# A change to a kernel

A Trainium2 kernel in raw Bass. Each change is traced through the code before it is run; then its result is given, and at the end why.

## The inputs

From the reference program:

~~~python
D_MODEL = 1024
BATCH = 1
SEQ = 512
DEPTH = 2
CTX_LEN = 256
GRID_W = 64
N_MOD = 9
ATTN_WIDTH = 512
CONV_WIDTH = 256
FOURIER_WIDTH = 256
MIX_WIDTH = ATTN_WIDTH + CONV_WIDTH + FOURIER_WIDTH
N_HEADS = 4
HEAD_DIM = 64
V_DIM = 2 * HEAD_DIM
QK_WIDTH = N_HEADS * 2 * HEAD_DIM
V_WIDTH = N_HEADS * V_DIM
ATTN_IN = 2 * QK_WIDTH + V_WIDTH
CONV_IN = 2 * CONV_WIDTH
IN_WIDTH = ATTN_IN + CONV_IN + FOURIER_WIDTH
CONV_K = 31
FOURIER_GROUPS = 4
FOURIER_GDIM = FOURIER_WIDTH // FOURIER_GROUPS
D_FF = 2816
ROPE_BASE = 10000.0
ROT_AXIS = HEAD_DIM // 2
Q_BLOCK = 128
EPS = 1e-6
kernel_name = "hybrid_diffattn_conformer_fnet_macaron_dit"
~~~

The reference program's inputs, by name, type and shape:

~~~text
x: float32 [1, 512, 1024]
c: float32 [1, 1024]
ctx: float32 [1, 256, 1024]
c_ctx: float32 [1024]
w_ada: float32 [2, 1024, 9216]
b_ada: float32 [2, 9216]
g_ffn1: float32 [2, 1024]
g_mix: float32 [2, 1024]
g_ffn2: float32 [2, 1024]
w_ffn1_gate: float32 [2, 1024, 2816]
w_ffn1_up: float32 [2, 1024, 2816]
w_ffn1_down: float32 [2, 2816, 1024]
w_ffn2_gate: float32 [2, 1024, 2816]
w_ffn2_up: float32 [2, 1024, 2816]
w_ffn2_down: float32 [2, 2816, 1024]
w_in: float32 [2, 1024, 2304]
lambda_q1: float32 [2, 64]
lambda_k1: float32 [2, 64]
lambda_q2: float32 [2, 64]
lambda_k2: float32 [2, 64]
g_subln: float32 [2, 128]
w_dw: float32 [2, 31, 256]
b_dw: float32 [2, 256]
g_conv_ln: float32 [2, 256]
b_conv_ln: float32 [2, 256]
w_pw: float32 [2, 256, 256]
b_pw: float32 [2, 256]
w_fourier: float32 [2, 256, 256]
b_fourier: float32 [2, 256]
w_out: float32 [2, 1024, 1024]
g_final: float32 [1024]
~~~

## The kernel

This version passes the check below. Parts that the changes do not touch are left out, as marked.

~~~python
import math
from contextlib import ExitStack
import numpy as np
import concourse.bass as bass
from concourse import mybir
DEPTH = 2
D = 1024
LAT, CTX = 512, 256
TOK = LAT + CTX
KD = D // 128
FF = 2816
GW = 256
NG = FF // GW
HEADS = 4
# ... lines 15 to 22 left out
RING = 3
TILE = 2048
LINE = HALF + LAT + HALF + CTX + HALF
BOTH = ((0, LAT), (LAT, CTX))
# ... lines 27 to 29 left out
ROW = {}
# ... lines 31 to 33 left out
    ROW[_name] = (_at, _n)
    _at += _n
# ... lines 36 to 41 stand in the diff
def segs_of(norm):
    return ONLY_LAT if norm >= 5 else BOTH
def seg_order(q):
    return (1, 0) if len(segs_of(q)) == 2 else (0,)
# ... lines 46 to 53 left out
def mix_segs(l):
    return BOTH if l < DEPTH - 1 else ONLY_LAT
def units_of(l):
    return [(h, s, t) for h in range(HEADS) for s in range(len(mix_segs(l))) for t in range(mix_segs(l)[s][1] // 128)]
class Plan:
    def __init__(self):
        self.n = 0
        self.bank = 0
        self.uses = [0] * 8
        self.slots = {}
        self.tiles = []
        self.raw = {}
        self.split = {}
# ... lines 67 to 70 left out
    def slot(self, key, bank=None):
        if bank is None:
            bank = self.bank
            self.bank = (bank + 1) % 8
        self.slots[key] = (self.n, bank, self.uses[bank])
        self.n += 1
        self.uses[bank] += 1
    def tile(self, key, split=True):
        self.raw[key] = len(self.tiles)
        self.tiles.append(key)
        if split:
            self.split[key] = self.nsplit
# ... lines 83 to 103 stand in the diff
    def ffn(self, f):
        ns = len(segs_of((0, 2, 3, 5)[f]))
        after = (1, 3, 4, 6)[f]
        def gate_up(g):
            if g == 0 and ns == 2:
                slots = [(w, f, g, c, s) for s in (1, 0) for c in range(2) for w in "gu"]
            else:
# ... lines 111 to 116 stand in the diff
            for j in range(KD):
                for s in range(ns):
                    self.slot(("d", f, g, j, s))
# ... lines 120 to 129 stand in the diff
            self.tile(("D", f, g - 1))
            gate_up(g)
            down(g - 1)
        self.tile(("D", f, NG - 1))
        for s in seg_order(after - 1 if ns == 2 else 5):
            for j in range(KD):
                self.slot(("d", f, NG - 1, j, s))
                if s == 0 and j == 3 and ns == 2:
                    self.slot(("stat", after, 1))
        self.used(("D", f, NG - 1), ("d", f, NG - 1, KD - 1, 0))
        self.slot(("stat", after, 0))
    def mix(self, l):
        ms = mix_segs(l)
        for v in range(2):
            self.tile(("V", l, v))
# ... lines 145 to 150 left out
        for c in range(2):
            self.tile(("conv", l, c))
# ... lines 153 to 155 left out
            self.used(("conv", l, c), ("conva", l, c, len(ms) - 1))
        self.tile(("four", l))
        nt = sum(n for _, n in ms) // 128
# ... lines 159 to 165 stand in the diff
                    for s in range(len(ss)):
                        self.slot((w, l, 2 * v + c, s))
                self.used((w, l, v), (w, l, 2 * v + 1, len(ss) - 1))
# ... lines 169 to 208 left out
        self.bank = 0
# ... lines 210 to 212 left out
        for v in range(4):
            self.tile(("out", l, v))
# ... lines 215 to 223 stand in the diff
            self.slot(("vec", i))
# ... lines 225 to 231 stand in the diff
            self.ffn(2 * l + 1)
# ... lines 233 to 238 stand in the diff
    plan = Plan()
    ctx = ExitStack()
    with ctx:
        used = [0]
        used[0] = (nc.sbuf_base + 31) // 32 * 32
        def at(name, shape, dt, offset):
            return nc.alloc_sbuf_tensor_at(name, shape, dt, offset=offset, align_bytes=4)
# ... lines 246 to 251 left out
        h_hi = sb("h_hi", [128, KD, TOK], R)
        h_lo_at = used[0]
        h_lo = sb("h_lo", [128, KD, TOK], R)
        raw = [sb(f"raw{i}", [128, TILE]) for i in range(RING)]
        w_hi = [sb(f"w_hi{i}", [128, TILE], R) for i in range(RING)]
        w_lo = [sb(f"w_lo{i}", [128, TILE], R) for i in range(RING)]
# ... lines 258 to 262 left out
        vcol = sb("vcol", [128, DEPTH, NROW])
        wdw = sb("wdw", [128, DEPTH, TAPS, 2])
        ccol = sb("ccol", [128, 3, KD])
        mod = sb("mod", [128, DEPTH, 72, 2])
        amul = sb("amul", [128, DEPTH, 3, KD, 2])
        gate = sb("gate", [128, DEPTH, 3, KD, 2])
# ... lines 269 to 275 left out
        M = (used[0] + 31) // 32 * 32
        S3 = 4 * TOK
# ... lines 278 to 280 left out
        prod = at("prod", [128, 2, TOK], F, M + 10 * S3)
        sq = at("sq", [128, 2, TOK], F, M + 12 * S3)
        std = at("std", [128, TOK], F, M + 2 * S3)
# ... lines 284 to 300 stand in the diff
        xN = at("xN", [128, TOK // 128, CONVW], F, M + 12 * S3)
        yline = at("yline", [128, 2, LINE], F, M + 14 * S3)
        acc_at = M + 14 * S3 + 4 * 2 * LINE
# ... lines 304 to 319 left out
        ps = ctx.enter_context(nc.psum_tensor("ps", [128, 8, 512], F))
        pflat = ps[:].rearrange("p b n -> p (b n)")
        def sem(name):
            return ctx.enter_context(nc.semaphore(name))
        products = sem("products")
        bank_free = [sem(f"bank_free{b}") for b in range(8)]
        raw_landed = [sem(f"raw_landed{i}") for i in range(RING)]
        w_hi_done = sem("w_hi_done")
        w_split = sem("w_split")
# ... lines 329 to 335 left out
        cpad_ready = sem("cpad_ready")
# ... lines 337 to 358 left out
        mix_ready = sem("mix_ready")
# ... lines 360 to 364 left out
        pad_zeroed = sem("pad_zeroed")
        block = ctx.enter_context(nc.Block())
        def lin(value, key, g, it):
# ... lines 368 to 370 left out
            step = value(key(g + 2)) - v
# ... lines 372 to 376 left out
        def wait_products(eng, key, g=None, it=None):
            eng.wait_ge(products, number(key) if g is None else lin(number, key, g, it))
        def wait_bank(pe, key, g=None, it=None):
            k0 = key if g is None else key(g)
            use = plan.slots[k0][2]
            if use or it is not None:
                pe.wait_ge(bank_free[plan.slots[k0][1]], use if g is None else lin(lambda k: plan.slots[k][2], key, g, it))
        def wait_freed(eng, key, g=None, it=None):
            k0 = key if g is None else key(g)
            eng.wait_ge(bank_free[plan.slots[k0][1]], freed(key) if g is None else lin(freed, key, g, it))
        def bank_of(key):
            return plan.slots[key][1]
        def pt(key, n=512):
            return ps[:, plan.slots[key][1], 0:n]
        def raw_of(key):
            return raw[plan.raw[key] % RING]
        arrived, total = {}, [0] * RING
        for key in plan.tiles:
            total[plan.raw[key] % RING] += 16 * {"conv": 2, "W": 4}.get(key[0], 1)
            arrived[key] = total[plan.raw[key] % RING]
        def wait_landed(eng, key, g=None, it=None):
# ... lines 398 to 402 left out
        split_keys = [k for k in plan.tiles if k in plan.split]
# ... lines 404 to 415 left out
        def load_sizes(key):
            dst = raw_of(key)
            k = key[0]
            if k == "ada":
                _, l, b, half = key
# ... lines 421 to 453 left out
        def _(sp):
# ... lines 455 to 485 left out
            def in_loop(f, k, g, it):
                key = (k, f, g)
                old, later = plan.tiles[plan.raw[key] - RING], plan.tiles[plan.raw[(k, f, g + 2)] - RING]
                was, step = plan.split[old] + 1, plan.split[later] - plan.split[old]
# ... lines 490 to 492 left out
            def side(f, g, quarters, it=None):
# ... lines 494 to 497 left out
                for q in quarters:
# ... lines 499 to 506 left out
                    sp.dma_start(side_raw[q % 2][:], src.rearrange("(k p) n -> p k n", p=128)).then_inc(side_landed[q % 2], 16)
            order = list(plan.tiles)
            i = 0
            while i < len(order):
# ... lines 511 to 521 left out
                    continue
                load(key)
# ... lines 524 to 532 stand in the diff
                    f, g = key[1], key[2]
                    side(f, g, (2, 3))
                    side(f, g + 1, (0, 1))
            for t in range(LAT // 128):
                wait_freed(sp, ("xout", t, 1))
                sp.dma_start(a["out"][0, 128 * t:128 * t + 128, :], onat[:, t % 2, :]).then_inc(out_landed[t % 2], 16)
            for i in range(2):
                sp.wait_ge(out_landed[i], 16 * (LAT // 128 // 2))
        @block.gpsimd
# ... lines 542 to 549 stand in the diff
                    pool.wait_ge(sq_done, sqcount(q, s, j))
                    if j > 1:
# ... lines 552 to 554 left out
        mm = nc.tensor.matmul
        def mm3(out, wh, wl, xh, xl, start, stop):
            mm(out, wh, xh, start=start, stop=False)
            mm(out, wh, xl, start=False, stop=False)
            return mm(out, wl, xh, start=False, stop=stop)
# ... lines 560 to 563 left out
        def _(pe):
            def wait_h(q, j, s):
                pe.wait_ge(h_ready, hcount(q, j, s))
            def wait_split(key, g=None, it=None):
                pe.wait_ge(w_split, (plan.split[key] + 1) if g is None else lin(lambda k: plan.split[k] + 1, key, g, it))
            def stat(q, s):
                o, n = BOTH[s]
# ... lines 571 to 583 stand in the diff
                            wait_landed(pe, key + (k // 4,))
                        q = k % 4
                        src = raw_of(key + (k // 4,))[:].rearrange("p (k n) -> p k n", k=4)
                        last = mm(ps[32 * q:32 * q + 32, bank_of(key), :], cpad[:, k, :], src[:, q, :],
                                  start=(k < 4), stop=(k >= 4), skip_group_check=True)
                        if k == 3:
# ... lines 590 to 603 stand in the diff
                q = NORM_OF[f]
                ss = segs_of(q)
                def gate_up(g, it=None):
                    for c in range(2):
                        for w in "gu":
# ... lines 609 to 612 left out
                            wh, wl = wk((w.upper(), f, g), KD)
                            for k in range(KD):
                                for s, (o, n) in enumerate(ss):
# ... lines 616 to 618 left out
                                    if k == KD - 1:
                                        last.then_inc(products, 1)
                def gate_up_first():
                    wait_split(("U", f, 0))
                    for s in seg_order(q):
                        o, n = ss[s]
                        for cs_ in ((0, 1),) if s == 1 else ((0,), (1,)):
                            for c in cs_:
# ... lines 627 to 632 stand in the diff
                                        wh, wl = wk((w.upper(), f, 0), KD)
                                        last = mm3(pt((w, f, 0, c, s), n), wh[:, k, 128 * c:128 * c + 128],
                                                   wl[:, k, 128 * c:128 * c + 128], h_hi[:, k, o:o + n],
# ... lines 636 to 641 stand in the diff
                    pe.wait_ge(hid_ready, n0 if it is None else it * 4 + n0)
                    wh, wl = wk(("D", f, g), 2)
                    for j in range(KD):
                        for s, (o, n) in enumerate(ss):
# ... lines 646 to 650 left out
                            last.then_inc(products, 1)
# ... lines 652 to 675 left out
                g, after = NG - 1, (1, 3, 4, 6)[f]
                wait_split(("D", f, g))
                pe.wait_ge(hid_ready, 2 * NG * f + 2 * g + 2)
                wh, wl = wk(("D", f, g), 2)
                for s in seg_order(q):
                    o, n = ss[s]
                    for j in range(KD):
                        key = ("d", f, g, j, s)
                        wait_bank(pe, key)
                        for c in range(2):
                            last = mm3(pt(key, n), wh[:, c, 128 * j:128 * j + 128], wl[:, c, 128 * j:128 * j + 128],
                                       hid_hi[:, g % 2, c, o:o + n], hid_lo[:, g % 2, c, o:o + n], c == 0, c == 1)
# ... lines 688 to 694 stand in the diff
                for slot, _, _ in outs:
                    wait_bank(pe, slot)
                for k in range(KD):
                    for slot, col, (o, n) in outs:
                        last = mm3(pt(slot, n), wh[:, k, col:col + 128], wl[:, k, col:col + 128],
                                   h_hi[:, k, o:o + n], h_lo[:, k, o:o + n], k == 0, k == KD - 1)
                        if k == KD - 1:
                            last.then_inc(products, 1)
            def rows(key, slots, q=None):
                wait_split(key)
                wh, wl = wk(key, KD)
                for t, slot in slots:
# ... lines 707 to 712 stand in the diff
                                   wh[:, k, :], wl[:, k, :], k == 0, k == KD - 1)
                        if k == KD - 1:
                            last.then_inc(products, 1)
            def mix(l):
                ms = mix_segs(l)
                ns = len(ms)
                q = 3 * l + 1
                for ts in ((4, 5), (0, 1, 2, 3)):
                    for v in range(2):
                        rows(("V", l, v), [(t, ("V", l, v, t)) for t in ts], q)
                for c in range(2):
# ... lines 724 to 730 stand in the diff
                fourier(l)
                conv_tail(l)
                attention(l)
                for h in range(HEADS):
                    for s, (o, n) in enumerate(ms):
                        key = ("hn", l, h, s)
                        wait_bank(pe, key)
                        pe.wait_ge(hsq_done, HEADS * sum(len(mix_segs(x)) for x in range(l)) + h * ns + s + 1)
                        mm(pt(key, n), ones[:], hsq[:, h, o:o + n], start=True, stop=True).then_inc(products, 1)
                order = (6, 7, 4, 5, 0, 1, 2, 3)
                for v, s in out_order(l):
                    key = ("out", l, v)
                    wait_split(key)
# ... lines 744 to 766 stand in the diff
                wait_landed(pe, ("C", l))
                wait_landed(pe, ("S", l))
                wait_landed(pe, ("W", l))
                wait_freed(pe, ("X", l, sum(n for _, n in ms) // 128 - 1))
                wait_freed(pe, ("X", l, sum(n for _, n in ms) // 128 - 2))
# ... lines 772 to 800 left out
            def conv_tail(l):
                ms = mix_segs(l)
                small = raw_of(("W", l))[:].rearrange("p (i k n) -> p i k n", i=4, k=2)
                ns = len(ms)
# ... lines 805 to 829 left out
            def attention(l):
# ... lines 831 to 836 left out
                for i in range(len(us) + 3):
# ... lines 838 to 868 left out
                    if 0 <= i - 3 < len(us):
# ... lines 870 to 880 left out
                        if t == ms[s][1] // 128 - 1:
                            last.then_inc(products, 1)
# ... lines 883 to 886 left out
            for i, n in enumerate((NROW, NROW, 2 * 2 * TAPS, 3 * KD)):
                nc.tensor.transpose(ps[:, bank_of(("vec", i)), 0:n], vstage[0:n, i, :], ident[0:n, 0:n]).then_inc(products, 1)
            pe.wait_ge(x_landed, 16 * (TOK // 128))
            for s, (o, n) in enumerate(BOTH):
                for j in range(KD):
                    key = ("xin", s, j)
                    wait_bank(pe, key)
                    for t in range(n // 128):
                        last = nc.tensor.transpose(ps[:, bank_of(key), 128 * t:128 * t + 128],
# ... lines 896 to 902 stand in the diff
                ffn(2 * l + 1)
            pe.wait_ge(y_done, KD)
            for t in range(LAT // 128):
                for half in range(2):
# ... lines 907 to 911 left out
                    last.then_inc(products, 1)
        act_fn = nc.scalar.activation
# ... lines 914 to 918 left out
        def _(act):
            steps = [0]
            def split(key, g=None, it=None):
                k0 = key if g is None else key(g)
                wait_landed(act, key, g, it)
                s = plan.split[k0]
                if s >= RING:
                    old = plan.lastuse[split_keys[s - RING]]
                    if g is None:
                        wait_products(act, old)
                    else:
                        step = number(plan.lastuse[split_keys[plan.split[key(g + 2)] - RING]]) - number(old)
                        act.wait_ge(products, number(old) if it is None else it * step + number(old))
                act_fn(w_hi[s % RING][:], raw_of(k0)[:], ACT.Copy).then_inc(w_hi_done, 1)
# ... lines 933 to 939 left out
            def root(q, s):
                o, n = BOTH[s]
                key = ("stat", q, s)
                wait_products(act, key)
                act_fn(std[:, o:o + n], pt(key, n), ACT.Sqrt, bias=epsc[:], scale=1.0 / D).then_inc(bank_free[bank_of(key)], 1)
            def high(q, s, js=range(KD)):
                o, n = BOTH[s]
                for j in js:
# ... lines 948 to 969 stand in the diff
                def hidden(g, it=None):
                    for c in range(2):
                        for s, (o, n) in enumerate(ss):
                            wait_products(act, lambda x: ("g", f, x, c, s), g, it)
                            act_fn(sil[:, c, o:o + n], pt(("g", f, g, c, s), n), ACT.Silu)\
                                .then_inc(bank_free[bank_of(("g", f, g, c, s))], 1)
                        wait_freed(act, lambda x: ("u", f, x, c, len(ss) - 1), g, it)
                        last_o = ss[-1][0] + ss[-1][1]
                        act_fn(hid_hi[:, g % 2, c, 0:last_o], prod[:, c, 0:last_o], ACT.Copy).then_inc(hid_hi_done, 1)
# ... lines 979 to 1015 left out
            def mix(l):
                ms = mix_segs(l)
                ns = len(ms)
# ... lines 1019 to 1025 stand in the diff
                    for v in range(2):
                        for t in ts:
                            copy(("V", l, v, t), vN[:, t, 256 * v:256 * v + 256], 256)
                        if t == 3:
                            split(next(rest))
                for c in range(2):
                    for s, (o, n) in enumerate(ms):
# ... lines 1033 to 1035 left out
                        act_fn(yline[:, c, at0:at0 + n], pt(key, n), ACT.Sigmoid).then_inc(bank_free[bank_of(key)], 1)
                    split(next(rest))
                for t in range(sum(n for _, n in ms) // 128):
# ... lines 1039 to 1050 stand in the diff
                            copy(("Z", l, j, w, s), zT[:, j, i, o:o + n], n)
                for j in range(2):
                    for s, (o, n) in enumerate(ms):
                        copy(("F", l, j, s), fT[:, j, o:o + n], n)
                def biased(kind, name, chunk0):
                    for p in range(2):
                        for s, (o, n) in enumerate(ms):
                            key = (kind, l, p, s)
                            wait_products(act, key)
                            col = ROW[name][0] + p
                            act_fn(h_hi[:, chunk0 + p, o:o + n], pt(key, n), ACT.Identity,
                                   bias=vcol[:, l, col:col + 1], scale=1.0).then_inc(mix_hi_done, 1)
# ... lines 1063 to 1140 left out
                    square(q, 1, j)
                split(("G", 2 * l + 1, 0))
# ... lines 1143 to 1153 stand in the diff
            for i, (n, dst) in enumerate(((NROW, vcol[:, 0, :]), (NROW, vcol[:, 1, :]),
                                          (4 * TAPS, wdw[:].rearrange("p l t c -> p (l t c)")),
                                          (3 * KD, ccol[:].rearrange("p i k -> p (i k)")))):
                wait_products(act, ("vec", i))
                act_fn(dst, ps[:, bank_of(("vec", i)), 0:n], ACT.Copy).then_inc(bank_free[bank_of(("vec", i))], 1)
            act.wait_ge(pool_const, 2)
# ... lines 1160 to 1170 stand in the diff
                ffn(2 * l + 1, [("G", 2 * l + 2, 0), ("U", 2 * l + 2, 0)] if l < DEPTH - 1 else [])
            for t in range(LAT // 128):
                if t >= 2:
                    act.wait_ge(out_landed[t % 2], 16 * (t // 2))
                for half in range(2):
                    key = ("xout", t, half)
                    wait_products(act, key)
                    act_fn(onat[:, t % 2, 512 * half:512 * half + 512], pt(key), ACT.Copy)\
                        .then_inc(bank_free[bank_of(key)], 1)
        dve_ = nc.vector
        tt, stt = dve_.tensor_tensor, dve_.scalar_tensor_tensor
        @block.vector
        def _(dve):
            steps = [0]
            def step(ins):
                ins.then_inc(dve_step, 1)
                steps[0] += 1
                return steps[0]
            def settle(back=0):
                if steps[0] - back > 0:
                    dve.wait_ge(dve_step, steps[0] - back)
# ... lines 1192 to 1197 stand in the diff
                o, n = BOTH[s]
                wait_freed(dve, ("stat", q, s))
                step(dve_.reciprocal(rstd[:, o:o + n], std[:, o:o + n]))
                settle()
            def scaled(q, s, js=range(KD)):
                o, n = BOTH[s]
                for j in js:
                    if j >= 2:
                        dve.wait_ge(h_ready, hcount(q, j - 2, s))
                    stt(out=tn[:, j % 2, o:o + n], in0=xT[:, j, o:o + n], scalar=amul[:, q // 3, q % 3, j, s:s + 1],
                        in1=rstd[:, o:o + n], op0=ALU.mult, op1=ALU.mult).then_inc(t_done, 1)
                    if j:
                        low(q, s, j - 1)
                    if j == KD - 1:
                        low(q, s, j)
            def low(q, s, j):
                o, n = BOTH[s]
# ... lines 1215 to 1233 stand in the diff
                g0 = ROW[("g_ffn1", "g_mix", "g_ffn2")[i]][0]
# ... lines 1235 to 1244 stand in the diff
                    if g not in SIDE_GROUPS[f]:
                        return
# ... lines 1247 to 1249 left out
                    for q in quarters:
                        landed = 16 * (2 * n + q // 2 + 1)
                        dve.wait_ge(side_landed[q % 2], landed if it is None else it * 64 + landed)
# ... lines 1253 to 1295 left out
                def add(g, js, it=None):
# ... lines 1297 to 1337 left out
                add(NG - 2, range(0, 4))
                split(("D", f, NG - 1))
# ... lines 1340 to 1347 stand in the diff
                        add_one(j, 0)
                    over_rms(q, 0)
                    for j in range(KD):
                        stt(out=xT[:, j, 0:LAT], in0=xT[:, j, 0:LAT], scalar=ccol[:, 2, j:j + 1], in1=rstd[:, 0:LAT],
                            op0=ALU.mult, op1=ALU.mult).then_inc(y_done, 1)
                    return
                for j in range(KD):
                    add_one(j, 1)
                for j in range(4):
# ... lines 1357 to 1363 stand in the diff
                    scaled(q, 1, (j - 4,))
                scaled(q, 1, range(4, KD))
                over_rms(q, 0)
                scaled(q, 0)
            def mix(l):
# ... lines 1369 to 1379 stand in the diff
                for c in range(2):
                    for s, (o, n) in enumerate(ms):
# ... lines 1382 to 1385 left out
                        tt(yline[:, c, at0:at0 + n], pt(key, n), yline[:, c, at0:at0 + n], ALU.mult)\
                            .then_inc(bank_free[bank_of(key)], 1)
# ... lines 1388 to 1421 left out
                def biased_low(kind, name, chunk0, before):
                    for p in range(2):
                        for s, (o, n) in enumerate(ms):
                            key = (kind, l, p, s)
                            col = ROW[name][0] + p
# ... lines 1427 to 1522 left out
                for h in range(HEADS):
                    for s, (o, n) in enumerate(ms):
# ... lines 1525 to 1527 left out
                        stt(out=qT[:, h, o:o + n], in0=qT[:, h, o:o + n], scalar=gsub[:, l:l + 1], in1=hst[:, h, o:o + n],
                            op0=ALU.mult, op1=ALU.mult).then_inc(ht_done, 1)
# ... lines 1530 to 1532 left out
                def add_out(j, s):
# ... lines 1534 to 1536 left out
                    stt(out=xT[:, j, o:o + n], in0=pt(key, n), scalar=gate[:, l, 1, j, s:s + 1], in1=xT[:, j, o:o + n],
                        op0=ALU.mult, op1=ALU.add).then_inc(bank_free[bank_of(key)], 1)
# ... lines 1539 to 1554 stand in the diff
                ms = mix_segs(l)
                for s, (o, n) in enumerate(ms):
# ... lines 1557 to 1562 stand in the diff
                    settle()
                    step(tt(lamp[:], lamv[:, l, 2 * i, :], lamv[:, l, 2 * i + 1, :], ALU.mult))
# ... lines 1565 to 1578 left out
            for s, (o, n) in enumerate(BOTH):
                for j in range(KD):
                    key = ("xin", s, j)
                    wait_products(dve, key)
# ... lines 1583 to 1598 stand in the diff
N_CONST = 4 + 6
def shape_tables():
# ... lines 1601 to 1621 left out
    sel = np.zeros((128, 2), np.float32)
# ... lines 1623 to 1646 left out
~~~

## The check

Each version is built for the chip and then run in the instruction-level simulator with its race detector on. The run must end, and the outputs must be finite and agree with the reference within bounds. A version can fail by a data race, a semaphore race, a deadlock, NaN or inf, wrong values, a read of memory that it has not written, or a refusal by the build. The simulator fills memory that was never written with NaN and refuses most reads of bytes that still belong to an earlier tile. The race detector takes semaphore waits and drains, with what follows from them, as order. Queue order serves between TensorE's matmuls and transposes, except in the row-tile case below; on another engine it does not order a compute instruction's write after an earlier compute instruction's read, whatever the distance. It also counts as data races, when nothing orders them, two engines on one PSUM bank and 32-partition quadrant, reads included; two matmuls from different row tiles of one tiling mode into one bank and quadrant; and two Pool instructions in which different Q7 cores both read or both write the same 16 partitions, the cores being counted from each operand's start partition. A wait on an engine's compute instruction covers its earlier compute instructions. Most reads of SBUF or PSUM bytes last written under another tensor's name are refused, padding included.

## Change 1, to the kernel above

~~~diff
--- before.py
+++ after.py
@@ -36,6 +36,7 @@
 NROW = _at
 NADA = 9 * D // 512
 FIRST_BLOCKS = (0, 1, 2, 3, 4, 5, NADA - 1)
+BEFORE, BETWEEN = FIRST_BLOCKS[:4], FIRST_BLOCKS[4:]
 SIDE_GROUPS = ({g: (0, 6 + g) for g in range(NG)}, {g: (1, g - 1) for g in range(1, NG)},
                {g: (1, NG - 2 + g) for g in range(1, NADA - (NG - 1) + 1)}, {})
 SIDE_AT = 5
@@ -83,21 +84,19 @@
             self.nsplit += 1
     def used(self, key, slot):
         self.lastuse[key] = slot
-    def ada(self, l):
-        last = None
-        for b in FIRST_BLOCKS:
+    def ada(self, blocks):
+        for n, b in enumerate(blocks):
             if b == 2:
                 for s in seg_order(0):
                     self.slot(("stat", 0, s))
-            self.slot(("ada", l, b))
-            if last is not None:
-                self.slot(("adaT", l, last))
-            last = b
-            self.tile(("ada", l, b, 0), split=False)
-            self.tile(("ada", l, b, 1), split=False)
-            self.used(("ada", l, b, 0), ("ada", l, b))
-            self.used(("ada", l, b, 1), ("ada", l, b))
-        self.slot(("adaT", l, last))
+            self.slot(("ada", 0, b))
+            if n:
+                self.slot(("adaT", 0, blocks[n - 1]))
+            self.tile(("ada", 0, b, 0), split=False)
+            self.tile(("ada", 0, b, 1), split=False)
+            self.used(("ada", 0, b, 0), ("ada", 0, b))
+            self.used(("ada", 0, b, 1), ("ada", 0, b))
+        self.slot(("adaT", 0, blocks[-1]))
     def side(self, f, g):
         if g in SIDE_GROUPS[f]:
             self.slot(("side", f, g), (self.bank + 4) % 8)
@@ -111,6 +110,8 @@
                 slots = [(w, f, g, c, s) for c in range(2) for w in "gu" for s in range(ns)]
             for key in slots:
                 self.slot(key)
+                if f == 0 and key == ("u", 0, 0, 1, 1):
+                    self.ada(BETWEEN)
             self.used(("G", f, g), ("g", f, g, 1, 0 if g == 0 else ns - 1))
             self.used(("U", f, g), ("u", f, g, 1, 0 if g == 0 else ns - 1))
         def down(g):
@@ -120,10 +121,10 @@
                 if j == SIDE_AT:
                     self.side(f, g + 1)
             self.used(("D", f, g), ("d", f, g, KD - 1, ns - 1))
+        self.tile(("G", f, 0))
+        self.tile(("U", f, 0))
         gate_up(0)
         self.side(f, 0)
-        self.tile(("G", f, 0))
-        self.tile(("U", f, 0))
         for g in range(1, NG):
             self.tile(("G", f, g))
             self.tile(("U", f, g))
@@ -159,7 +160,7 @@
         for t in range(nt):
             self.slot(("X", l, t))
         self.used(("four", l), ("X", l, nt - 1))
-        for w, ss in (("K", BOTH), ("Q", ms)):
+        for w, ss in (("Q", ms), ("K", BOTH)):
             for v in range(2):
                 self.tile((w, l, v))
                 for c in range(2):
@@ -215,9 +216,9 @@
         for v, s in out_order(l):
             for c in range(2):
                 self.slot(("out", l, 2 * v + c, s))
+                if (v, c, s) == (2, 0, 0) and len(ms) == 2:
+                    self.slot(("stat", 3 * l + 2, 1))
             self.used(("out", l, v), ("out", l, 2 * v + 1, s))
-            if (v, s) == (2, 0) and len(ms) == 2:
-                self.slot(("stat", 3 * l + 2, 1))
         self.slot(("stat", 3 * l + 2, 0))
     def build(self):
         for i in range(4):
@@ -225,7 +226,7 @@
         for s in range(2):
             for j in range(KD):
                 self.slot(("xin", s, j))
-        self.ada(0)
+        self.ada(BEFORE)
         for l in range(DEPTH):
             self.ffn(2 * l)
             self.mix(l)
@@ -233,6 +234,8 @@
         for t in range(LAT // 128):
             for half in range(2):
                 self.slot(("xout", t, half))
+POOL_SPLITS = {1: (("V", 0, 0), ("V", 0, 1)), 2: (("U", 1, 0),), 3: (("G", 2, 0), ("U", 2, 0)),
+               4: (("V", 1, 0), ("V", 1, 1)), 5: (("U", 3, 0),)}
 def trunk(nc, a):
     F, R = mybir.dt.float32, mybir.dt.float32r
     ALU, ACT, AX = mybir.AluOpType, mybir.ActivationFunctionType, mybir.AxisListType
@@ -284,17 +287,17 @@
         rstd = at("rstd", [128, TOK], F, M + 3 * S3)
         tn = at("tn", [128, 2, TOK], F, M + 6 * S3)
         sqsum = at("sqsum", [128, TOK], F, M + 8 * S3)
-        cpad = at("cpad", [128, KD, 32], F, M + 14 * S3)
+        cpad = at("cpad", [128, KD, 32], F, M + 9 * S3)
         side_raw = [at(f"side_raw{i}", [128, 2, 512], F, M + 14 * S3 + 4096 * i) for i in range(2)]
         side_acc = at("side_acc", [128, 2, 512], F, M + 14 * S3 + 8192)
         side_col = at("side_col", [128, 8, 32], F, M + 12 * S3)
-        sel = at("sel", [128, 2], F, M + 14 * S3 + 1024)
-        lamw = at("lamw", [128, 4], F, M + 14 * S3 + 1024 + 8)
+        sel = at("sel", [128, 2], F, M + 9 * S3 + 1024)
+        lamw = at("lamw", [128, 4], F, M + 9 * S3 + 1024 + 8)
         xnat = at("xnat", [128, TOK // 128, D], F, M)
         vstage = at("vstage", [128, 4, 128], F, M + 10 * S3)
         lamv = at("lamv", [128, DEPTH, 4, HD], F, M + 10 * S3 + 2048)
         lamp = at("lamp", [128, HD], F, M + 10 * S3 + 2048 + 2048)
-        part = at("part", [128, 2, 512], F, M + 14 * S3 + 2048)
+        part = at("part", [128, 2, 512], F, M + 10 * S3)
         kT = at("kT", [128, HEADS, TOK], F, M)
         qT = at("qT", [128, HEADS, TOK], F, M + 4 * S3)
         vN = at("vN", [128, TOK // 128, QKW], F, M + 8 * S3)
@@ -524,9 +527,7 @@
                 i += 1
                 if key[0] == "U" and key[2] == 0:
                     f = key[1]
-                    if f == 0:
-                        wait_products(sp, ("adaT", 0, FIRST_BLOCKS[-1]))
-                    elif f == 1:
+                    if f == 1:
                         wait_products(sp, ("O", 0, HEADS - 1, len(mix_segs(0)) - 1))
                     side(f, 0, (0, 1))
                 if key[0] == "D":
@@ -542,8 +543,20 @@
         def _(pool):
             nc.gpsimd.memset(ones[:], 1.0).then_inc(pool_const, 1)
             nc.gpsimd.memset(epsc[:], EPS).then_inc(pool_const, 1)
+            def split(key):
+                n = plan.split[key]
+                pool.wait_ge(w_hi_done, n + 1)
+                pool.wait_ge(w_split, n)
+                nc.gpsimd.tensor_tensor(w_lo[n % RING][:], raw_of(key)[:], w_hi[n % RING][:].bitcast(F), ALU.subtract)\
+                    .then_inc(w_split, 1)
             for q in range(3 * DEPTH + 1):
+                for key in POOL_SPLITS.get(q, ()):
+                    if q % 3 != 2:
+                        split(key)
                 for s, j in square_order(q):
+                    if q % 3 == 2 and (s, j) == (0, 6):
+                        for key in POOL_SPLITS[q]:
+                            split(key)
                     if j == 0:
                         continue
                     o, n = BOTH[s]
@@ -571,13 +584,13 @@
                 wait_bank(pe, ("stat", q, s))
                 pe.wait_ge(squares_added, addcount(q, s, KD - 1))
                 mm(pt(("stat", q, s), n), ones[:], sqsum[:, o:o + n], start=True, stop=True).then_inc(products, 1)
-            def ada(l):
+            def ada(blocks):
                 pe.wait_ge(cpad_ready, 4)
-                for n, b in enumerate(FIRST_BLOCKS):
+                for n, b in enumerate(blocks):
                     if b == 2:
                         for s in seg_order(0):
                             stat(0, s)
-                    key = ("ada", l, b)
+                    key = ("ada", 0, b)
                     wait_bank(pe, key)
                     for k in range(KD):
                         if k % 4 == 0:
@@ -590,14 +603,15 @@
                             last.then_inc(ada_half, 1)
                     last.then_inc(products, 1)
                     if n:
-                        turn(l, n - 1)
-                turn(l, len(FIRST_BLOCKS) - 1)
-            def turn(l, n):
-                wait_freed(pe, ("ada", l, FIRST_BLOCKS[n]))
-                key = ("adaT", l, FIRST_BLOCKS[n])
+                        turn(blocks[n - 1])
+                turn(blocks[-1])
+            def turn(b):
+                wait_freed(pe, ("ada", 0, b))
+                key = ("adaT", 0, b)
                 wait_bank(pe, key)
                 for i in range(4):
-                    last = mm(ps[:, bank_of(key), 2 * i:2 * i + 2], part[:, n % 2, 128 * i:128 * i + 128], sel[:],
+                    last = mm(ps[:, bank_of(key), 2 * i:2 * i + 2],
+                              part[:, FIRST_BLOCKS.index(b) % 2, 128 * i:128 * i + 128], sel[:],
                               start=True, stop=True, skip_group_check=True)
                 last.then_inc(products, 1)
             def ffn(f):
@@ -627,6 +641,8 @@
                                 for w in "gu":
                                     wait_bank(pe, (w, f, 0, c, s))
                             for k in range(KD):
+                                if k == 2 and s == 1 and q:
+                                    stat(q, 0)
                                 wait_h(q, k, s)
                                 for c in cs_:
                                     for w in "gu":
@@ -636,6 +652,8 @@
                                                    h_lo[:, k, o:o + n], k == 0, k == KD - 1)
                                         if k == KD - 1:
                                             last.then_inc(products, 1)
+                        if f == 0 and s == 1:
+                            ada(BETWEEN)
                 def down(g, it=None):
                     wait_split(lambda x: ("D", f, x), g, it)
                     n0 = 2 * NG * f + 2 * g + 2
@@ -688,7 +706,8 @@
                         last.then_inc(products, 1)
                         if s == 0 and j == 3 and len(ss) == 2:
                             stat(after, 1)
-                stat(after, 0)
+                if len(ss) == 1:
+                    stat(after, 0)
             def columns(key, outs, q):
                 wait_split(key)
                 wh, wl = wk(key, KD)
@@ -707,6 +726,8 @@
                     wait_bank(pe, slot)
                 for k in range(KD):
                     if q is not None:
+                        if k == 5 and slots[0][1] == ("V", key[1], 0, 4):
+                            stat(q, 0)
                         wait_h(q, k, 0 if slots[0][0] < 4 else 1)
                     for t, slot in slots:
                         last = mm3(pt(slot, 256), h_hi[:, k, 128 * t:128 * t + 128], h_lo[:, k, 128 * t:128 * t + 128],
@@ -724,7 +745,7 @@
                     columns(("conv", l, c), [(("conv" + w, l, c, s), 128 if w == "g" else 0, ms[s])
                                              for w in "ga" for s in range(ns)], q)
                 rows(("four", l), [(t, ("X", l, t)) for t in range(sum(n for _, n in ms) // 128)])
-                for w, ss in (("K", BOTH), ("Q", ms)):
+                for w, ss in (("Q", ms), ("K", BOTH)):
                     for v in range(2):
                         columns((w, l, v), [((w, l, 2 * v + c, s), 128 * c, ss[s]) for c in range(2)
                                             for s in range(len(ss))], q)
@@ -744,23 +765,25 @@
                     wh, wl = wk(key, KD)
                     o, n = ms[s]
                     outs = [(("out", l, 2 * v + c, s), 128 * c) for c in range(2)]
-                    for slot, _ in outs:
-                        wait_bank(pe, slot)
-                    for i, k in enumerate(order):
-                        if v == 0 and k >= 6:
-                            wait_freed(pe, ("Fo", l, k - 6, s))
-                        elif v == 0 and k >= 4:
-                            wait_freed(pe, ("pw", l, k - 4, s))
-                        elif v == 0:
-                            pe.wait_ge(mix_ready, HEADS * sum(len(mix_segs(x)) for x in range(l)) + k * ns + s + 1)
-                        for slot, col in outs:
-                            last = mm3(pt(slot, n), wh[:, k, col:col + 128], wl[:, k, col:col + 128],
-                                       h_hi[:, k, o:o + n], h_lo[:, k, o:o + n], i == 0, i == KD - 1)
-                            if i == KD - 1:
-                                last.then_inc(products, 1)
-                    if (v, s) == (2, 0) and ns == 2:
-                        stat(q + 1, 1)
-                stat(q + 1, 0)
+                    for slots in ((outs,) if v == 0 else ((x,) for x in outs)):
+                        for slot, _ in slots:
+                            wait_bank(pe, slot)
+                        for i, k in enumerate(order):
+                            if v == 0 and k >= 6:
+                                wait_freed(pe, ("Fo", l, k - 6, s))
+                            elif v == 0 and k >= 4:
+                                wait_freed(pe, ("pw", l, k - 4, s))
+                            elif v == 0:
+                                pe.wait_ge(mix_ready, HEADS * sum(len(mix_segs(x)) for x in range(l)) + k * ns + s + 1)
+                            for slot, col in slots:
+                                last = mm3(pt(slot, n), wh[:, k, col:col + 128], wl[:, k, col:col + 128],
+                                           h_hi[:, k, o:o + n], h_lo[:, k, o:o + n], i == 0, i == KD - 1)
+                                if i == KD - 1:
+                                    last.then_inc(products, 1)
+                        if slots[0][0] == ("out", l, 4, 0) and ns == 2:
+                            stat(q + 1, 1)
+                if ns == 1:
+                    stat(q + 1, 0)
             def fourier(l):
                 ms = mix_segs(l)
                 small = raw_of(("W", l))[:].rearrange("p (i k n) -> p i k n", i=4, k=2)
@@ -896,7 +919,7 @@
                                                    xnat[:, o // 128 + t, 128 * j:128 * j + 128], ident[:])
                     last.then_inc(products, 1)
             pe.wait_ge(pool_const, 2)
-            ada(0)
+            ada(BEFORE)
             for l in range(DEPTH):
                 ffn(2 * l)
                 mix(l)
@@ -948,22 +971,19 @@
                     act.wait_ge(t_done, hcount(q, j, s))
                     act_fn(h_hi[:, j, o:o + n], tn[:, j % 2, o:o + n], ACT.Identity,
                            bias=mod[:, q // 3, 24 * (q % 3) + j, s:s + 1], scale=1.0).then_inc(h_hi_done, 1)
-            def ada(l):
-                act.wait_ge(pad_zeroed, l + 1)
-                for v in range(2):
-                    act_fn(cpad[:, :, v], ccol[:, v, :], ACT.Silu).then_inc(cpad_ready, 1)
-                    act_fn(ccol[:, v, :], ccol[:, v, :], ACT.Silu).then_inc(cpad_ready, 1)
-                for n, b in enumerate(FIRST_BLOCKS):
+            def ada(blocks):
+                for b in blocks:
                     if b == 1:
                         for s, j in square_order(0):
                             square(0, s, j)
                     if b == 2:
                         for s in seg_order(0):
                             root(0, s)
-                    key = ("ada", l, b)
+                    key = ("ada", 0, b)
                     wait_products(act, key)
+                    n = FIRST_BLOCKS.index(b)
                     if n >= 2:
-                        wait_products(act, ("adaT", l, FIRST_BLOCKS[n - 2]))
+                        wait_products(act, ("adaT", 0, FIRST_BLOCKS[n - 2]))
                     act_fn(part[:, n % 2, :], pt(key), ACT.Copy).then_inc(bank_free[bank_of(key)], 1)
             def ffn(f, nxt):
                 ss = segs_of(NORM_OF[f])
@@ -1019,7 +1039,7 @@
                 def copy(key, dst, n):
                     wait_products(act, key)
                     act_fn(dst, pt(key, n), ACT.Copy).then_inc(bank_free[bank_of(key)], 1)
-                rest = iter([("conv", l, 0), ("conv", l, 1), ("four", l), ("K", l, 0), ("K", l, 1), ("Q", l, 0), ("Q", l, 1),
+                rest = iter([("conv", l, 0), ("conv", l, 1), ("four", l), ("Q", l, 0), ("Q", l, 1), ("K", l, 0), ("K", l, 1),
                              ("out", l, 0), ("out", l, 1), ("out", l, 2), ("out", l, 3)])
                 split(next(rest))
                 for ts in ((4, 5), (0, 1, 2, 3)):
@@ -1039,12 +1059,12 @@
                     copy(("X", l, t), xN[:, t, :], 256)
                 split(next(rest))
                 for h in range(HEADS):
-                    copy(("K", l, h, 1), kT[:, h, LAT:TOK], CTX)
+                    for s, (o, n) in enumerate(ms):
+                        copy(("Q", l, h, s), qT[:, h, o:o + n], n)
                     if h == 1:
                         split(next(rest))
                 for h in range(HEADS):
-                    for s, (o, n) in enumerate(ms):
-                        copy(("Q", l, h, s), qT[:, h, o:o + n], n)
+                    copy(("K", l, h, 1), kT[:, h, LAT:TOK], CTX)
                 for j in range(2):
                     for i, w in enumerate("CS"):
                         for s, (o, n) in enumerate(ms):
@@ -1143,11 +1163,13 @@
                 for j in range(4, KD):
                     square(q, 1, j)
                 square(q, 0, 4)
+                root(q, 1)
+                high(q, 1, (0, 1))
                 square(q, 0, 5)
                 split(("U", 2 * l + 1, 0))
-                root(q, 1)
-                high(q, 1)
+                high(q, 1, (2, 3, 4))
                 square(q, 0, 6)
+                high(q, 1, (5, 6, 7))
                 square(q, 0, 7)
                 root(q, 0)
                 high(q, 0)
@@ -1160,11 +1182,16 @@
             wait_freed(act, ("vec", 3))
             act.wait_ge(lam_dot, 1)
             act_fn(lamw[:, 0:2 * DEPTH], lamw[:, 0:2 * DEPTH], ACT.Exp).then_inc(lam_exp, 1)
-            ada(0)
+            act.wait_ge(pad_zeroed, 1)
+            for v in range(2):
+                act_fn(cpad[:, :, v], ccol[:, v, :], ACT.Silu).then_inc(cpad_ready, 1)
+                act_fn(ccol[:, v, :], ccol[:, v, :], ACT.Silu).then_inc(cpad_ready, 1)
+            ada(BEFORE)
             split(("G", 0, 0))
             split(("U", 0, 0))
-            for s in seg_order(0):
-                high(0, s)
+            high(0, 1)
+            ada(BETWEEN)
+            high(0, 0)
             for l in range(DEPTH):
                 ffn(2 * l, [("V", l, 0), ("V", l, 1)])
                 mix(l)
@@ -1192,6 +1219,8 @@
             def split(key, g=None, it=None):
                 k0 = key if g is None else key(g)
                 s = plan.split[k0]
+                if g is None and s and any(split_keys[s - 1] in x for x in POOL_SPLITS.values()):
+                    dve.wait_ge(w_split, s)
                 dve.wait_ge(w_hi_done, s + 1 if g is None else lin(lambda k: plan.split[k] + 1, key, g, it))
                 tt(w_lo[s % RING][:], raw_of(k0)[:], w_hi[s % RING][:].bitcast(F), ALU.subtract).then_inc(w_split, 1)
             def over_rms(q, s):
@@ -1215,19 +1244,19 @@
                 dve.wait_ge(h_hi_done, hcount(q, j, s))
                 stt(out=h_lo[:, j, o:o + n], in0=tn[:, j % 2, o:o + n], scalar=mod[:, q // 3, 24 * (q % 3) + j, s:s + 1],
                     in1=h_hi[:, j, o:o + n].bitcast(F), op0=ALU.add, op1=ALU.subtract).then_inc(h_ready, 1)
-            def ada(l):
-                dve_.memset(cpad[:], 0.0).then_inc(pad_zeroed, 1)
-                for b in FIRST_BLOCKS:
-                    key = ("adaT", l, b)
+            def ada(blocks):
+                for b in blocks:
+                    key = ("adaT", 0, b)
                     wait_products(dve, key)
-                    dve_.tensor_copy(mod[:, l, 4 * b:4 * b + 4, :],
+                    dve_.tensor_copy(mod[:, 0, 4 * b:4 * b + 4, :],
                                      ps[:, bank_of(key), 0:8].rearrange("p (j v) -> p j v", v=2)).then_inc(bank_free[bank_of(key)], 1)
-                for b in FIRST_BLOCKS:
-                    wait_freed(dve, ("adaT", l, b))
-                dve.wait_ge(cpad_ready, 4)
-                modulation(l, 0)
-            def modulation(l, i):
-                m = slice(24 * i, 24 * i + 24)
+                    if b == 2:
+                        for s in seg_order(0):
+                            over_rms(0, s)
+                for b in blocks:
+                    wait_freed(dve, ("adaT", 0, b))
+            def shift_scale(l, i):
+                m = slice(24 * i, 24 * i + 16)
                 for v in range(2):
                     step(tt(mod[:, l, m, v], mod[:, l, m, v], vcol[:, l, m], ALU.add))
                 settle()
@@ -1235,10 +1264,15 @@
                 for v in range(2):
                     step(stt(out=amul[:, l, i, :, v], in0=mod[:, l, 24 * i + 8:24 * i + 16, v], scalar=1.0,
                              in1=vcol[:, l, g0:g0 + KD], op0=ALU.add, op1=ALU.mult))
-                step(dve_.tensor_scalar(gate[:, l, i, :, :], mod[:, l, 24 * i + 16:24 * i + 24, :],
-                                        1.0 if i == 1 else 0.5, None, ALU.mult))
                 settle()
-            def ffn(f, nxt):
+            def gates(l, i):
+                m = slice(24 * i + 16, 24 * i + 24)
+                for v in range(2):
+                    step(tt(mod[:, l, m, v], mod[:, l, m, v], vcol[:, l, m], ALU.add))
+                settle()
+                step(dve_.tensor_scalar(gate[:, l, i, :, :], mod[:, l, m, :], 1.0 if i == 1 else 0.5, None, ALU.mult))
+                settle()
+            def ffn(f):
                 ss = segs_of(NORM_OF[f])
                 i = 2 * (f % 2)
                 def side(g, quarters, it=None):
@@ -1340,8 +1374,6 @@
                 add(NG - 2, range(4, SIDE_AT + 1))
                 side_end(NG - 1)
                 add(NG - 2, range(SIDE_AT + 1, KD))
-                for key in nxt:
-                    split(key)
                 q = (1, 3, 4, 6)[f]
                 if len(ss) == 1:
                     for j in range(KD):
@@ -1357,7 +1389,7 @@
                     add_one(j, 0)
                 if SIDE_GROUPS[f]:
                     dve.wait_ge(side_done, side_number((f, max(SIDE_GROUPS[f]))) + 1)
-                modulation(q // 3, q % 3)
+                shift_scale(q // 3, q % 3)
                 over_rms(q, 1)
                 for j in range(4, KD):
                     add_one(j, 0)
@@ -1369,11 +1401,13 @@
                 ms = mix_segs(l)
                 ns = len(ms)
                 n_line = LAT if ns == 1 else LAT + HALF + CTX
-                modulation(l, 2)
+                gates(l, 1)
+                shift_scale(l, 2)
+                gates(l, 2)
                 for c in range(2):
                     for at0 in (0, C_LAT + LAT, C_CTX + CTX)[:ns + 1]:
                         step(dve_.memset(yline[:, c, at0:at0 + HALF], 0.0))
-                rest = iter([("conv", l, 0), ("conv", l, 1), ("four", l), ("K", l, 0), ("K", l, 1), ("Q", l, 0), ("Q", l, 1),
+                rest = iter([("conv", l, 0), ("conv", l, 1), ("four", l), ("Q", l, 0), ("Q", l, 1), ("K", l, 0), ("K", l, 1),
                              ("out", l, 0), ("out", l, 1), ("out", l, 2), ("out", l, 3)])
                 for _ in range(3):
                     split(next(rest))
@@ -1539,16 +1573,18 @@
                 q = 3 * l + 2
                 for v, s in out_order(l):
                     add_out(2 * v, s)
+                    if ns == 2 and (v, s) == (2, 0):
+                        over_rms(q, 1)
+                        scaled(q, 1, (0, 1))
+                    if ns == 2 and (v, s) == (3, 0):
+                        scaled(q, 1, (5, 6, 7))
                     add_out(2 * v + 1, s)
+                    if ns == 2 and (v, s) == (2, 0):
+                        scaled(q, 1, (2, 3, 4))
                     if (v, s) == (0, ns - 1):
                         split(next(rest))
                     if (v, s) == (1, ns - 1):
                         split(("G", 2 * l + 1, 0))
-                    if (v, s) == (2, 0):
-                        split(("U", 2 * l + 1, 0))
-                        if ns == 2:
-                            over_rms(q, 1)
-                            scaled(q, 1)
                 over_rms(q, 0)
                 scaled(q, 0)
             def head_low(l, h, before):
@@ -1557,6 +1593,7 @@
                     dve.wait_ge(mix_hi_done, before + h * len(ms) + s + 1)
                     tt(h_lo[:, h, o:o + n], qT[:, h, o:o + n], h_hi[:, h, o:o + n].bitcast(F), ALU.subtract)\
                         .then_inc(mix_ready, 1)
+            dve_.memset(cpad[:], 0.0).then_inc(pad_zeroed, 1)
             dve.wait_ge(const_landed, 16 * N_CONST)
             for l in range(DEPTH):
                 for i in range(2):
@@ -1583,16 +1620,21 @@
                     dve_.tensor_copy(xT[:, j, o:o + n], pt(key, n)).then_inc(bank_free[bank_of(key)], 1)
             for i in range(4):
                 wait_freed(dve, ("vec", i))
-            ada(0)
+            dve.wait_ge(cpad_ready, 4)
+            ada(BEFORE)
             split(("G", 0, 0))
             split(("U", 0, 0))
-            for s in seg_order(0):
-                over_rms(0, s)
-                scaled(0, s)
+            shift_scale(0, 0)
+            scaled(0, 1)
+            ada(BETWEEN)
+            gates(0, 0)
+            scaled(0, 0)
             for l in range(DEPTH):
-                ffn(2 * l, [("V", l, 0), ("V", l, 1)])
+                if l:
+                    gates(l, 0)
+                ffn(2 * l)
                 mix(l)
-                ffn(2 * l + 1, [("G", 2 * l + 2, 0), ("U", 2 * l + 2, 0)] if l < DEPTH - 1 else [])
+                ffn(2 * l + 1)
 LAM_INIT = [0.8 - 0.6 * math.exp(-0.3 * l) for l in range(DEPTH)]
 SWAP = [(i + 16) % 32 for i in range(32)]
 SMALL = ("dft_cos", "dft_sin", "dft_cos_ctx", "dft_sin_ctx")
~~~

### Trace

**Step 1. The diff, hunk by hunk.**
- Constants: `BEFORE` = (0,1,2,3), and `BETWEEN` = (4,5,17), since `NADA` = 9*1024/512 = 18.
- `Plan.ada(blocks)`: the ada and adaT slots and the raw tiles for a sub-list.
- `Plan.ffn`: `self.ada(BETWEEN)` is inserted after slot ("u",0,0,1,1); the G and U tiles move ahead of `gate_up(0)`.
- `Plan.mix`: Q before K; the stat slot follows ("out",l,4,0).
- `Plan.build`: `ada(BEFORE)`; `POOL_SPLITS` is new.
- Layout: `cpad`, `sel`, `lamw` go to M+9*S3, `part` to M+10*S3.
- SP: the adaT wait ahead of the side load for f=0 goes.
- Pool: some w_lo splits, raising `w_split`.
- PE: `ada(blocks)`, `turn(b)`, stats inside later loops, `ada(BETWEEN)` between s=1 and s=0, Q/K order, out loop.
- ACT: `ada(blocks)`, Q/K order, a finer `high`, a new start-up order.
- DVE: a `w_split` wait, `ada(blocks)`, `shift_scale` and `gates`, interleaved `scaled`, a new start-up order.

**Step 2. Moved buffers at start-up.** S3 = 4*768 = 3072 bytes. `xnat` takes 6*1024*4 = 24576 bytes, which is M to M+8*S3. `sqsum` takes M+8*S3 to M+9*S3. `cpad` takes 8*32*4 = 1024 bytes at M+9*S3, `sel` the next 8, `lamw` the next 16, all below `vstage` at M+10*S3.

`part` is 4096 bytes and covers `vstage` (2048) and `lamv` (2048). Can ACT's first write of `part` meet a pending read? ACT has passed `wait_products(act, ("vec", i))` for all four transposes of `vstage`, and `act.wait_ge(lam_dot, 1)` for the lambda products. The line raising `lam_dot` is left out, but the name and `lamw` being ready for `Exp` point to an increment after the `lamv` reads. Nothing printed is wrong here.

**Step 3. `part` against `prod`.** Both start at M+10*S3. Can DVE write `prod` while PE still reads `part` for a late turn? DVE's `ada(BETWEEN)` runs `wait_products(dve, key)` for every adaT before `ffn` begins, so the turn reads come first. That closes it.

**Step 4. Data for norm 0 and its gate.** `shift_scale(0, 0)` reads `mod` chunks 0 to 15, written from blocks 0 to 3, which are `BEFORE`. `gates(0, 0)` reads chunks 16 to 23, blocks 4 and 5, in `BETWEEN`. DVE passes `wait_freed` for each block before either. These bytes are ready.

**Step 5. Order of `products`.** Plan for f=0, g=0: `for s in (1, 0) for c in range(2) for w in "gu"`, so s=1 gives g0, u0, g1, u1, then `ada(BETWEEN)`. PE with `s == 1` uses `cs_` = (0,1) and increments at k=7 in the order g0, u0, g1, u1, then calls `ada(BETWEEN)`. Within it, plan and PE agree: ada4, ada5, adaT4, ada17, adaT5, adaT17. The counts match.

**Step 6. Banks of the inserted slots.** `slot` hands out `self.bank` round robin over 8. Counting from 0:
- vec: slots 0 to 3. xin: 2*8 = 16, slots 4 to 19.
- `ada(BEFORE)`: ada0 (20), ada1 (21), adaT0 (22), stat 1 (23), stat 0 (24), ada2 (25), adaT1 (26), ada3 (27), adaT2 (28), adaT3 (29).
- s=1 of the first group: g c0 (30, bank 6), u c0 (31, bank 7), g c1 (32, bank 0), u c1 (33, bank 1).
- `ada(BETWEEN)`: ada4 (34, bank 2), ada5 (35, bank 3), adaT4 (36, bank 4), ada17 (37, bank 5), adaT5 (38, bank 6), adaT17 (39, bank 7).

Four gate slots and six ada slots make ten in eight banks. adaT5 therefore shares bank 6 with ("g",0,0,0,1), and adaT17 bank 7 with ("u",0,0,0,1). Is bank 6 free by then?

**Step 7. What PE needs for adaT5.** Bank 6 earlier holds slots 6, 14, 22 and 30, so adaT5 has use 4. `turn` calls `wait_bank(pe, key)`, which does `pe.wait_ge(bank_free[6], 4)`. Slots 6 and 14 (xin) and 22 (adaT0) are freed by DVE copies and give 3. The fourth increment must come from the reader of ("g",0,0,0,1).

That reader is ACT's `hidden`: `act_fn(sil[:, c, o:o + n], pt(("g", f, g, c, s), n), ACT.Silu)` with `.then_inc(bank_free[...], 1)`, inside ACT's `ffn`.

**Step 8. Can ACT reach `ffn`?** ACT's order is `high(0, 1)`, `ada(BETWEEN)`, `high(0, 0)`, then `ffn(0, ...)`.
- In `ada(BETWEEN)`, block 4 (n=4) waits for adaT2, block 5 (n=5) for adaT3, block 17 (n=6) for adaT4. PE issues all of these before adaT5, so ACT gets through.
- `high(0, 0)` does `act.wait_ge(t_done, hcount(q, j, s))` at j=0, s=0. That increment comes from DVE's `scaled(0, 0)`.

DVE's order is `scaled(0, 1)`, `ada(BETWEEN)`, `gates(0, 0)`, `scaled(0, 0)`. Its `ada(BETWEEN)` does `wait_products(dve, ("adaT", 0, 5))` at the second trip. PE raises that count only at the end of `turn(5)`.

The circle: PE in `turn(5)` waits for bank 6, freed by ACT's `hidden(0)`; ACT waits in `high(0, 0)` for DVE; DVE waits for PE's `turn(5)`.

**Step 9. Could left-out lines break the circle?** Some of ACT's `ffn` is left out, and it could treat group 0 in another order of s. That would not matter, since ACT is stopped before entering `ffn`. Even the printed `hidden` loop takes s=0 first, which PE produces after `ada(BETWEEN)`. The start-up lines of ACT and DVE after `ada(BEFORE)` are printed whole. After `__init__`, the one plan line that sets `self.bank = 0` belongs to `mix`, after this point.

**Step 10. Does anything fail before the stall?** PE reaches the s=1 matmuls: the G and U splits follow `ada(BEFORE)` on ACT and DVE. `high(0, 1)` pairs with `scaled(0, 1)`, where `low` releases `h_ready`. The raw ring: G is tile 8, U 9, the first `BETWEEN` tiles are 10 to 12, and G and U are split before `BETWEEN` needs more. The side load for f=0 goes to M+14*S3, which `cpad` and `part` have left. `sil`'s own address is left out, but `sil` is written only after the stall.

The Pool splits of q=1 and later, the stat moves and the Q/K swap all lie beyond the stall.

**Step 11. Weighing.** The start-up data moves close. The bank count does not: ten slots run through eight banks while the four gate banks cannot be freed until `ada(BETWEEN)` has finished. All three engines wait in order, so no schedule avoids it. The forecast is a hang in the first feed-forward block, with PE at `wait_bank` for ("adaT", 0, 5).

Verdict before the run: it deadlocks (chance of passing: 3 in 100).

### Result

The version deadlocked.

~~~text
DeadlockException: Deadlock detected!
simulate(): machine quiescent with 35 timeline(s) still parked — deadlock:
  core 0 I-11083: parked on SemWait { wait: SyncWait { sync_type: semaphore, id: 130, ant_name: Some("t_done"), wait_mode: sem_ge_imm, wait_value: Some(9), wait_reg: None }, receive_overhead_ns: 8 }
  core 0 I-12854: parked on SemWait { wait: SyncWait { sync_type: semaphore, id: 100, ant_name: Some("products"), wait_mode: sem_ge_imm, wait_value: Some(39), wait_reg: None }, receive_overhead_ns: 7 }
[cut]
~~~

## Trying a fix

Steps 6 to 8 found this fault. The `products` wait for 39 is DVE's for adaT5, slot 38 plus one; `t_done` at 9 is ACT's `high(0, 0)` at j=0, after eight of s=1. The message is cut before PE's wait. The six inserted slots must keep to the four banks ahead, leaving `self.bank` unmoved.

~~~diff
--- before.py
+++ after.py
@@ -85,17 +85,18 @@
     def used(self, key, slot):
         self.lastuse[key] = slot
-    def ada(self, blocks):
+    def ada(self, blocks, banks=()):
+        banks = iter(banks)
         for n, b in enumerate(blocks):
             if b == 2:
                 for s in seg_order(0):
                     self.slot(("stat", 0, s))
-            self.slot(("ada", 0, b))
+            self.slot(("ada", 0, b), next(banks, None))
             if n:
-                self.slot(("adaT", 0, blocks[n - 1]))
+                self.slot(("adaT", 0, blocks[n - 1]), next(banks, None))
             self.tile(("ada", 0, b, 0), split=False)
             self.tile(("ada", 0, b, 1), split=False)
             self.used(("ada", 0, b, 0), ("ada", 0, b))
             self.used(("ada", 0, b, 1), ("ada", 0, b))
-        self.slot(("adaT", 0, blocks[-1]))
+        self.slot(("adaT", 0, blocks[-1]), next(banks, None))
     def side(self, f, g):
         if g in SIDE_GROUPS[f]:
@@ -112,5 +113,5 @@
                 self.slot(key)
                 if f == 0 and key == ("u", 0, 0, 1, 1):
-                    self.ada(BETWEEN)
+                    self.ada(BETWEEN, [(self.bank + i % 4) % 8 for i in range(6)])
             self.used(("G", f, g), ("g", f, g, 1, 0 if g == 0 else ns - 1))
             self.used(("U", f, g), ("u", f, g, 1, 0 if g == 0 else ns - 1))
~~~

The inserted slots take banks 2, 3, 4, 5, 2, 3. adaT5 needs only the release of ada4, adaT17 that of ada5, and both come from ACT copies already due. The s=0 gate slots then take 2 to 5, clear of 6, 7, 0, 1, and group 1 starts at bank 6, the same distance as before the change. The numbering of `products` stays. The risk is a later fault hidden so far, in the Pool splits or the moved stats, where ACT's left-out lines matter. Chance of passing: 77 in 100.

The patched version passed the check.

The pass confirms that the circle is gone and that the later Pool splits, moved stats and Q/K order pass with it; the patched version was not run on a chip. The patch cures the fault and gives up no part of the change.

"adaT5 needs only the release of ada4, adaT17 that of ada5" is too narrow: `wait_freed(pe, ("ada", 0, b))` in `turn` also waits for ada5 and ada17.

## Why change 1 failed

The deciding rule is in the code: `wait_bank` holds PE until `bank_free` counts every earlier use of the slot's bank. Before the change the whole `ada` ran ahead of any gate matmul, so no unread gate result held a bank.

A chip would hang too (not run): the Trainium skill's page on debugging hangs names an unsatisfiable set of semaphore waits as a cause.

The trace in hindsight. Steps 6 to 8 decided it, and they hold. Step 2 rested on a left-out line for `lam_dot` and judged it by the name; step 9 covered left-out lines of ACT's `ffn` by showing that ACT never enters it. The first result settles that the start-up gets as far as the turn of block 5. It leaves the later Pool splits, stat moves and Q/K swap untested; the patched version keeps them and passes.

To carry over. When work is moved between producing PSUM results and their evacuation, count the slots allotted in between against the eight banks, and check whether the engine that frees a reused bank must first wait for that same work.
